# A change to a kernel

A Trainium2 kernel in Tile for eight cores. Each change is traced through the code before it is run; then its result is given, and at the end why.

## The reference

~~~python
import jax, jax.numpy as jnp
from jax import lax
import numpy as np
D_MODEL = 1024
BATCH = 1
SEQ = 1024
DEPTH = 1
CHUNK = 128
GM_GROUPS = 8
GM_WIDTH = 512
GM_GROUP_DIM = GM_WIDTH // GM_GROUPS
N_HEADS = 8
N_KV_HEADS = 2
HEAD_DIM = 64
Q_PER_KV = N_HEADS // N_KV_HEADS
Q_WIDTH = N_HEADS * HEAD_DIM
KV_WIDTH = N_KV_HEADS * HEAD_DIM
WINDOW = 128
BLOCK = 128
N_BRANCH = 2
D_FF = ((-(-8 * D_MODEL // 3) + 255) // 256) * 256
IN_WIDTH = 2 * GM_WIDTH + Q_WIDTH + 2 * KV_WIDTH + N_BRANCH * D_MODEL
N_MOD = 6
EPS = 1e-6
NEG_INF = -1e30
kernel_name = "hybrid_gmlp_swa_alibi_adaln_encoder"
def rmsnorm(x, gain):
    xf = x.astype(jnp.float32)
    y = xf * lax.rsqrt(jnp.mean(xf * xf, axis=-1, keepdims=True) + EPS)
    return (y * gain.astype(jnp.float32)).astype(x.dtype)
def alibi_slopes():
    h = jnp.arange(1, N_HEADS + 1, dtype=jnp.float32)
    return jnp.exp2(-8.0 * h / N_HEADS)
def gmlp_branch(u, v, v_gain, w_s, b_s):
    b, s, _ = u.shape
    u = jax.nn.gelu(u)
    v = rmsnorm(jax.nn.gelu(v), v_gain)
    v = v.reshape(b, s // CHUNK, CHUNK, GM_GROUPS, GM_GROUP_DIM)
    mixed = jnp.einsum('gts,bnsgc->bntgc', w_s, v) + b_s.T[None, None, :, :, None]
    return u * mixed.reshape(b, s, GM_WIDTH)
def window_attention_branch(q, k, v, q_gain, k_gain, sink):
    b, s, _ = q.shape
    nb = s // BLOCK
    q = rmsnorm(q.reshape(b, s, N_HEADS, HEAD_DIM), q_gain)
    k = rmsnorm(k.reshape(b, s, N_KV_HEADS, HEAD_DIM), k_gain)
    v = v.reshape(b, s, N_KV_HEADS, HEAD_DIM)
    qb = q.reshape(b, nb, BLOCK, N_KV_HEADS, Q_PER_KV, HEAD_DIM)
    def band(t):
        tp = jnp.pad(t, ((0, 0), (BLOCK, BLOCK), (0, 0), (0, 0)))
        tp = tp.reshape(b, nb + 2, BLOCK, N_KV_HEADS, HEAD_DIM)
        return jnp.concatenate([tp[:, :-2], tp[:, 1:-1], tp[:, 2:]], axis=2)
    kb, vb = band(k), band(v)
    logits = jnp.einsum('bnqkgd,bnskd->bnkgqs', qb, kb).astype(jnp.float32) * (HEAD_DIM ** -0.5)
    qi = jnp.arange(BLOCK)[:, None]
    kj = jnp.arange(3 * BLOCK)[None, :]
    dist = jnp.abs(kj - BLOCK - qi)
    kpos = jnp.arange(nb)[:, None] * BLOCK - BLOCK + jnp.arange(3 * BLOCK)[None, :]
    valid = (dist <= WINDOW)[None] & ((kpos >= 0) & (kpos < s))[:, None, :]
    slopes = alibi_slopes().reshape(N_KV_HEADS, Q_PER_KV)
    bias = -slopes[:, :, None, None] * dist.astype(jnp.float32)[None, None]
    logits = jnp.where(valid[None, :, None, None], logits + bias[None, None], NEG_INF)
    sink_logit = jnp.broadcast_to(
        sink.astype(jnp.float32).reshape(1, 1, N_KV_HEADS, Q_PER_KV, 1, 1),
        logits.shape[:-1] + (1,))
    probs = jax.nn.softmax(jnp.concatenate([logits, sink_logit], axis=-1), axis=-1)[..., :-1]
    out = jnp.einsum('bnkgqs,bnskd->bnqkgd', probs.astype(vb.dtype), vb)
    return out.reshape(b, s, Q_WIDTH)
def hybrid_layer(x, c, w_ada, b_ada, norm1_g, w_in, gm_v_g, gm_w_s, gm_b_s,
                 q_norm_g, k_norm_g, attn_sink, w_a, w_b, w_o, norm2_g,
                 w_ffn_in, w_ffn_out):
    mod = jax.nn.silu(c) @ w_ada + b_ada
    sh1, sc1, gt1, sh2, sc2, gt2 = jnp.split(mod[:, None, :], N_MOD, axis=-1)
    h = rmsnorm(x, norm1_g) * (1.0 + sc1) + sh1
    z = h @ w_in
    cuts = np.cumsum([GM_WIDTH, GM_WIDTH, Q_WIDTH, KV_WIDTH, KV_WIDTH, D_MODEL]).tolist()
    u, v, q, k, va, gate_a, gate_b = jnp.split(z, cuts, axis=-1)
    a_out = gmlp_branch(u, v, gm_v_g, gm_w_s, gm_b_s) @ w_a
    b_out = window_attention_branch(q, k, va, q_norm_g, k_norm_g, attn_sink) @ w_b
    merged = jax.nn.sigmoid(gate_a) * a_out + jax.nn.sigmoid(gate_b) * b_out
    x = x + gt1 * (merged @ w_o)
    h2 = rmsnorm(x, norm2_g) * (1.0 + sc2) + sh2
    f_gate, f_up = jnp.split(h2 @ w_ffn_in, 2, axis=-1)
    x = x + gt2 * ((jax.nn.silu(f_gate) * f_up) @ w_ffn_out)
    return x
def setup_float32(seed: int = 0) -> dict:
    key = jax.random.key(0)
    ks = jax.random.split(key, 20)
    f32 = jnp.float32
    def nrm(k, shape, scale):
        return jax.random.normal(k, shape, f32) * scale
    def gain(k, shape):
        return 1.0 + 0.02 * jax.random.normal(k, shape, f32)
    L, D = DEPTH, D_MODEL
    return {
        "x": nrm(ks[0], (BATCH, SEQ, D), 1.0),
        "c": nrm(ks[1], (BATCH, D), 1.0),
        "w_ada": nrm(ks[2], (L, D, N_MOD * D), 0.5 * D ** -0.5),
        "b_ada": nrm(ks[3], (L, N_MOD * D), 0.02),
        "norm1_g": gain(ks[4], (L, D)),
        "w_in": nrm(ks[5], (L, D, IN_WIDTH), D ** -0.5),
        "gm_v_g": gain(ks[6], (L, GM_WIDTH)),
        "gm_w_s": nrm(ks[7], (L, GM_GROUPS, CHUNK, CHUNK), CHUNK ** -0.5),
        "gm_b_s": gain(ks[8], (L, GM_GROUPS, CHUNK)),
        "q_norm_g": gain(ks[9], (L, HEAD_DIM)),
        "k_norm_g": gain(ks[10], (L, HEAD_DIM)),
        "attn_sink": nrm(ks[11], (L, N_HEADS), 0.5),
        "w_a": nrm(ks[12], (L, GM_WIDTH, D), GM_WIDTH ** -0.5),
        "w_b": nrm(ks[13], (L, Q_WIDTH, D), Q_WIDTH ** -0.5),
        "w_o": nrm(ks[14], (L, D, D), D ** -0.5),
        "norm2_g": gain(ks[15], (L, D)),
        "w_ffn_in": nrm(ks[16], (L, D, 2 * D_FF), D ** -0.5),
        "w_ffn_out": nrm(ks[17], (L, D_FF, D), D_FF ** -0.5),
    }
def reference_float32(x, c, w_ada, b_ada, norm1_g, w_in, gm_v_g, gm_w_s, gm_b_s,
              q_norm_g, k_norm_g, attn_sink, w_a, w_b, w_o, norm2_g,
              w_ffn_in, w_ffn_out):
    for l in range(DEPTH):
        x = hybrid_layer(x, c, w_ada[l], b_ada[l], norm1_g[l], w_in[l], gm_v_g[l],
                         gm_w_s[l], gm_b_s[l], q_norm_g[l], k_norm_g[l], attn_sink[l],
                         w_a[l], w_b[l], w_o[l], norm2_g[l], w_ffn_in[l], w_ffn_out[l])
    return x
_drawn_inputs = setup_float32
def setup_float32(seed=0):
    import zlib
    import numpy as np
    out = dict(_drawn_inputs(seed))
    spreads = {}
    factors = {'b_ada': 2.792,
     'norm1_g': 8.0,
     'gm_v_g': 8.0,
     'gm_b_s': 8.0,
     'q_norm_g': 8.0,
     'k_norm_g': 8.0,
     'attn_sink': 8.0,
     'norm2_g': 8.0}
    for name, (base, spread) in spreads.items():
        noise = np.random.default_rng([zlib.crc32(name.encode()), seed]).standard_normal(out[name].shape)
        drawn = base * np.exp(spread * noise) if base else spread * noise
        out[name] = __import__('jax').numpy.asarray(drawn.astype(out[name].dtype))
    for name, factor in factors.items():
        out[name] = (out[name] * factor).astype(out[name].dtype)
    return out
def setup_inputs():
    return {k: jnp.asarray(v).astype(jnp.bfloat16) for k, v in setup_float32(0).items()}
def reference(**inputs):
    out = reference_float32(**{k: v.astype(jnp.float32) for k, v in inputs.items()})
    return jax.tree.map(lambda v: v.astype(jnp.bfloat16), out)
~~~

## The kernel

This version passes the check below.

~~~python
import numpy as np
import ml_dtypes
import concourse.bass as bass
import concourse.tile as tile
from concourse import mybir
from concourse.masks import make_identity
from concourse.replica_groups import logical_to_physical_core_id as l2p
from concourse.libnrt import get_dma_mask_from_physical, CoreAddress
F32 = mybir.dt.float32
BF = mybir.dt.bfloat16
ALU = mybir.AluOpType
AF = mybir.ActivationFunctionType
ET = mybir.EngineType
MUL, ADD, MIN, POW = ALU.mult, ALU.add, ALU.min, ALU.pow
EPS = 1e-6
NFT = 11
PIECES = ((0, 0, 256), (0, 256, 256), (1, 0, 256), (1, 256, 256))
def input_shard_spec():
    return {
        "x": (None, ("core_a", "core_b"), None),
        "c": (None, ("core_a", "core_b", "hbm")),
        "w_ada": (None, ("core_a", "core_b", "hbm"), None),
        "gm_v_g": (None, "hbm"),
        "gm_w_s": (None, "hbm", None, None),
        "gm_b_s": (None, "hbm", None),
        "attn_sink": (None, "hbm"),
        "w_a": (None, None, "hbm"),
        "w_b": (None, None, "hbm"),
        "w_o": (None, "hbm", None),
        "w_ffn_out": (None, "hbm", None),
    }
def route(arm, dst_rank):
    base = arm.logical - arm.logical % 8
    to = l2p(base + dst_rank, arm.node_id_4)
    a = CoreAddress.from_physical(to)
    return dict(pid=a.pnc, routing_id=a.rid, dma_engine_mask=get_dma_mask_from_physical(arm.pa.phys, to))
def bias_table():
    tab = np.zeros((8, 128, 768), np.float32)
    for b in range(8):
        p0 = b - b % 2
        sc = 1.0 if b % 2 == 0 else 1.0 / 16
        q = np.arange(128)[:, None]
        s = np.arange(128)[None, :]
        for i in range(2):
            for kk in range(3):
                kb, qb = p0 - 1 + i + kk, p0 + i
                dist = np.abs(kb * 128 + s - qb * 128 - q)
                ok = (dist <= 128) & (0 <= kb < 8)
                tab[b, :, i * 384 + kk * 128:i * 384 + kk * 128 + 128] = np.where(ok, dist * sc, 1e30)
    return tab.reshape(1024, 768).astype(ml_dtypes.bfloat16)
def kernel(tc, ins, outs):
    nc = tc.nc
    V, S, G, PE, SP = nc.vector, nc.scalar, nc.gpsimd, nc.tensor, nc.sync
    out = outs[0]
    tab = nc.inline_tensor(bias_table(), name="bias_base")
    loads = []
    def after(d, other):
        tc.add_manual_dep(d.ins, other.ins.name, mybir.DependencyInfo(mybir.DependencyClass.Sync, mybir.DependencyReason.DATA), reason="queue depth")
    def load(dst, src, depth=3, dep=None):
        d = SP.dma_start(out=dst, in_=src)
        if dep is not None:
            after(d, dep)
        elif depth and len(loads) >= depth:
            after(d, loads[-depth])
        loads.append(d)
        return d
    def small(dst, src):
        SP.dma_start(out=dst, in_=src)
    with tc.sbuf_pool(name="sb", bufs=1) as sb, tc.sbuf_pool(name="wk", bufs=2) as wk, \
            tc.psum_pool(name="ps", bufs=8) as pp, \
            tc.manual_schedule(engines={ET.PE, ET.DVE, ET.Activation, ET.Pool, ET.SP}):
        def T(name, shape, dt=BF, on=None):
            return sb.tile(shape, dt, name=name, tag=on or name)
        def bank(shape, dt=F32):
            return pp.tile(shape, dt, name="bank", tag="bank")
        cs = T("cs", [128, 1]); ada1 = T("ada1", [128, 2048]); ada2 = T("ada2", [128, 4096])
        xs = T("xs", [128, 2, 1024])
        wqkv = T("wqkv", [128, 8, 384]); wv = T("wv", [128, 8, 256]); wu = T("wu", [128, 8, 256])
        wga = T("wga", [128, 8, 512]); wgb = T("wgb", [128, 8, 512])
        ws = T("ws", [128, 4, 128]); wsT = T("wsT", [128, 4, 128])
        base = T("base", [128, 768]); bias = T("bias", [128, 4, 768])
        wa = T("wa", [128, 4, 512]); wb = T("wb", [128, 4, 512]); wo = T("wo", [128, 4, 1024])
        wfi = [T(f"wfi{c}", [128, 2, 8, 512]) for c in range(2)]
        wfos = []
        pack = T("pack", [66, 128]); sink = T("sink", [128, 4]); vgain = T("vgain", [128, 256])
        bsb = T("bsb", [128, 2, 128])
        all1 = T("all1", [128, 8, 16], F32); all2 = T("all2", [128, 8, 32], F32)
        kv = T("kv", [128, 4, 192])
        svx = T("svx", [128, 2], F32); svr = T("svr", [128, 2], F32)
        ina = T("ina", [128, 2, 2, 128]); inb = T("inb", [128, 2, 2, 128])
        inar = T("inar", [128, 2, 2, 128]); inbr = T("inbr", [128, 2, 2, 128])
        prx = T("prx", [128, 2, 8, 128])
        erx = T("erx", [128, 2, 512])
        gat = [T(f"gat{q}", [128, 8, n]) for q, (blk, c0, n) in enumerate(PIECES)]
        xT = T("xT", [128, 2, 8, 128]); hT = T("hT", [128, 8, 256])
        w_ada = ins["w_ada"][0]
        small(xs[:, 0, :], ins["x"][0, 0:128, :])
        small(cs[:], ins["c"][0, :].unsqueeze(1))
        S.dma_start(out=ada1[:], in_=w_ada[:, 0:2048])
        small(xs[:, 1, :], ins["x"][0, 128:256, :])
        rows = [(pack[0:48, :], ins["b_ada"][0, :].rearrange("(k p) -> k p", p=128))]
        for i, nm in enumerate(("norm1_g", "norm2_g")):
            rows.append((pack[48 + 8 * i:56 + 8 * i, :], ins[nm][0, :].rearrange("(k p) -> k p", p=128)))
        for i, nm in enumerate(("q_norm_g", "k_norm_g")):
            rows.append((pack[64 + i:65 + i, :].rearrange("p (d n) -> p d n", d=2), ins[nm][0:1, :].unsqueeze(1).to_broadcast([1, 2, 64])))
        rows.append((sink[:], ins["attn_sink"][0, :].partition_broadcast(128)))
        pid = SP.partition_id()
        h = pid % 2
        warm = T("warm", [128, 512])
        V.memset(warm[:], 0.0)
        ones = T("ones", [128, 1])
        V.memset(ones[:], 1.0)
        onesf = T("onesf", [128, 128], F32)
        V.memset(onesf[:], 1.0)
        oneb = T("oneb", [128, 128])
        V.memset(oneb[:], 1.0)
        nhalf = T("nhalf", [128, 12], F32)
        V.memset(nhalf[:], -0.5)
        idf = T("idf", [128, 128], F32); idb = T("idb", [128, 128])
        make_identity(nc, idf[:])
        V.tensor_copy(idb[:], idf[:])
        tiny = T("tiny", [128, 1], F32)
        S.activation(tiny[:], nhalf[:, 0:1], AF.Gelu_apprx_tanh)
        wt = bank([128, 512])
        def heat(n):
            for _ in range(n):
                PE.matmul(wt[:], warm[:, 0:128], warm[:], start=True, stop=True)
        heat(8)
        with tc.collective(replica_groups=[list(range(8))], sems=20,
                           shared_outs=[t[:] for t in (all1, all2, svr, inar, inbr, prx, erx, *gat)] + [kv[:, 0, :], kv[:, 3, :]]) as cc:
            sem = list(cc.sems)
            hp = G.partition_id() % 2
            nsem = [0]
            def newsem():
                nsem[0] += 1
                return sem[nsem[0] - 1]
            def p2p(*pairs, wait=True):
                ss = [newsem() for _ in pairs]
                for arm in tc.SwitchCoreId([ET.Pool], n=128):
                    for (dst, src), s in zip(pairs, ss):
                        cc.remote_dma(dst, src, remote_sem=s, **route(arm, arm.logical % 8 ^ 1))
                def got():
                    for (dst, src), s in zip(pairs, ss):
                        cc.wait_inc(s, 16, acquire=[dst])
                return got() if wait else got
            def hops(arm, src_rank):
                return bin(get_dma_mask_from_physical(l2p(arm.logical - arm.logical % 8 + src_rank, arm.node_id_4), arm.pa.phys)).count("1")
            th = T("th", [128, 1], F32); thc = T("thc", [128, 1], F32); cb = T("cb", [128, 1])
            S.activation(th[:], cs[:], AF.Tanh, scale=0.5)
            for dst, src in rows:
                S.dma_start(out=dst, in_=src)
            V.tensor_scalar(thc[:], th[:], 0.5, 0.5, MUL, ADD)
            V.tensor_tensor(cb[:], thc[:], cs[:], MUL)
            xh = T("xh", [128, 2, 1024])
            ss = T("ssx", [128, 2, 2], F32); sm = T("smx", [128, 2], F32); rs = T("rsx", [128, 2], F32)
            def sumsq(i):
                S.activation(xh[:, i, 0:512], xs[:, i, 0:512], AF.Square, scale=1.0 / 32, accum_out=ss[:, i, 0:1])
                V.tensor_tensor_reduce(xh[:, i, 512:1024], xs[:, i, 512:1024], xs[:, i, 512:1024], 1.0 / 1024, EPS, MUL, ADD, accum_out=ss[:, i, 1:2])
            def rstd(i):
                V.tensor_tensor(sm[:, i:i + 1], ss[:, i, 0:1], ss[:, i, 1:2], ADD)
                G.tensor_tensor(rs[:, i:i + 1], sm[:, i:i + 1], nhalf[:, 0:1], POW)
            xr = [bank([128, 8, 128], BF) for _ in range(2)]
            xp = [bank([128, 8, 128], BF) for _ in range(2)]
            def xtrans(dst, src, i):
                for k in range(8):
                    PE.transpose(dst[i][:, k, :], src[:, i, k * 128:k * 128 + 128], idb[:])
            def gemv(w, n):
                m = bank([128, n])
                for j in range(n):
                    PE.matmul(m[:, j:j + 1], w[:, j * 128:j * 128 + 128], cb[:], start=True, stop=True)
                return m
            def spread(m, every, n, name):
                part = T("gm" + name, [128, n], F32)
                d = V.tensor_copy(part[:], m[:])
                sm_ = newsem()
                inc = cc.remote_dma_broadcast_einops(every[:], part[:], remote_sem=sm_, repeat="R p f -> S p R f")
                return d, lambda: cc.wait_inc(sm_, inc, acquire=[every[:]])
            def gather_mod(every, n, bias_, name):
                t = T("md" + name, [128, n], F32)
                V.tensor_reduce(t[:], every[:].rearrange("p r f -> p f r"), mybir.AxisListType.X, ADD)
                V.tensor_tensor(t[:], t[:], bias_, ADD)
                return t
            def xnorm(i):
                V.tensor_scalar(xh[:, i, :], xs[:, i, :], rs[:, i:i + 1], None, MUL)
            sumsq(0)
            rstd(0)
            xtrans(xr, xs, 0)
            xnorm(0)
            m1 = gemv(ada1, 16)
            sent1, got1 = spread(m1, all1, 16, "1")
            sumsq(1)
            rstd(1)
            xtrans(xp, xh, 0)
            xtrans(xr, xs, 1)
            pk = bank([128, 66], BF)
            PE.transpose(pk[:], pack[:], idb[0:66, 0:66])
            vec = T("vec", [128, 66], F32)
            V.tensor_copy(vec[:], pk[:])
            for c in (8, 32):
                V.tensor_scalar(vec[:, c:c + 8], vec[:, c:c + 8], 1.0, None, ADD)
            got1()
            w_in = ins["w_in"][0].rearrange("(k p) n -> p k n", p=128)
            load(wqkv[:, 0:4, 0:256], w_in[:, 0:4, bass.ds(1024 + h * 256, 256)], depth=0)
            def load_kv(k0, dep=None):
                for j in (0, 1):
                    load(wqkv[:, k0:k0 + 4, 256 + j * 64:320 + j * 64], w_in[:, k0:k0 + 4, bass.ds(1536 + j * 128 + h * 64, 64)], depth=0, dep=dep)
            load_kv(0)
            load(wqkv[:, 4:8, 0:256], w_in[:, 4:8, bass.ds(1024 + h * 256, 256)], dep=sent1)
            load_kv(4)
            load(base[:], tab[bass.ds(pid * 128, 128), :], depth=0)
            load(wv[:, 0:4, :], w_in[:, 0:4, bass.ds(512 + h * 256, 256)], depth=0)
            load(wv[:, 4:8, :], w_in[:, 4:8, bass.ds(512 + h * 256, 256)])
            load(wu[:, 0:4, :], w_in[:, 0:4, bass.ds(h * 256, 256)])
            load(wu[:, 4:8, :], w_in[:, 4:8, bass.ds(h * 256, 256)])
            smalls = []
            smalls.append((vgain[:], ins["gm_v_g"][0, :].partition_broadcast(128)))
            for par in (0, 1):
                smalls.append((bsb[par * 64:par * 64 + 64, :, :], ins["gm_b_s"][0].rearrange("(gp par) t -> par gp t", par=2)[par].partition_broadcast(64)))
            for w, col in ((wga, 1792), (wgb, 2816)):
                for k0 in (0, 2, 4, 6):
                    load(w[:, k0:k0 + 2, :], w_in[:, k0:k0 + 2, bass.ds(col + h * 512, 512)])
                    if smalls:
                        small(*smalls.pop(0))
                if w is wga:
                    load(ws[:], ins["gm_w_s"][0].rearrange("g t s -> t g s"))
            for k in range(0, 4096, 1024):
                load(ada2[:, k:k + 1024], w_ada[:, 2048 + k:3072 + k])
            for w, nm in ((wa, "w_a"), (wb, "w_b")):
                r = ins[nm][0]
                load(w[:, 0:2, :], r[bass.ds(h * 256, 256), :].rearrange("(k p) n -> p k n", p=128))
                load(w[:, 2:4, :], r[bass.ds(256 - h * 256, 256), :].rearrange("(k p) n -> p k n", p=128))
            for k in range(4):
                load(wo[:, k, :], ins["w_o"][0, k * 128:k * 128 + 128, :])
            w_fi = ins["w_ffn_in"][0].rearrange("(k p) n -> p k n", p=128)
            fi = lambda gu, c: w_fi[:, :, bass.ds(h * 1408 + gu * 2816 + c * 512, 512 if c < 2 else 384)]
            def load_fi(c):
                for k0 in (0, 2, 4, 6):
                    for gu in (0, 1):
                        load(wfi[c][:, gu, k0:k0 + 2, :], fi(gu, c)[:, k0:k0 + 2, :])
            def load_fi2():
                for gu, on in enumerate(("ada2", "wqkv")):
                    w = T(f"wfi2{gu}", [128, 8, 384], on=on)
                    wfi2.append(w)
                    for k0, k1 in ((0, 3), (3, 6), (6, 8)):
                        load(w[:, k0:k1, :], fi(gu, 2)[:, k0:k1, :])
            wfi2 = []
            def load_fo():
                places = ((0, 2, "xs"), (2, 2, "xh"), (4, 2, "ada1"), (6, 2, "wv"), (8, 2, "wu"), (10, 1, "hT"))
                ws_ = [T(f"wfo{f0}", [128, nf, 1024], on=on) for f0, nf, on in places]
                for c0, off in ((512, 512 - h * 512), (0, h * 512)):
                    for w, (f0, nf, on) in zip(ws_, places):
                        src = ins["w_ffn_out"][0, f0 * 128:(f0 + nf) * 128, :].rearrange("(f p) n -> p f n", p=128)
                        load(w[:, :, c0:c0 + 512], src[:, :, bass.ds(off, 512)])
                for w, (f0, nf, on) in zip(ws_, places):
                    wfos.extend(w[:, f, :] for f in range(nf))
            load_fi(0)
            load_fi(1)
            md1 = gather_mod(all1, 16, vec[:, 0:16], "1")
            sh1 = md1[:, 0:8]
            a1 = T("a1", [128, 8], F32)
            xnorm(1)
            V.tensor_tensor(a1[:], md1[:, 8:16], vec[:, 48:56], MUL)
            heat(2)
            xtrans(xp, xh, 1)
            for k in range(8):
                for i in range(2):
                    if i == 0:
                        V.tensor_scalar(hT[:, k, 0:128], xp[0][:, k, :], a1[:, k:k + 1], sh1[:, k:k + 1], MUL, ADD)
                    else:
                        S.activation(hT[:, k, 128:256], xp[1][:, k, :], AF.Identity, bias=sh1[:, k:k + 1], scale=a1[:, k:k + 1])
            A = [bank([128, 384]) for _ in range(2)]
            VP = bank([128, 2, 256])
            def z_mm(out_, k, i, w):
                PE.matmul(out_, hT[:, k, i * 128:i * 128 + 128], w, start=k == 0, stop=k == 7)
            for k, i in [(0, 0), (1, 0)] + [(k + 2 * (1 - i), i) for k in range(6) for i in (1, 0)] + [(6, 1), (7, 1)]:
                z_mm(A[i][:], k, i, wqkv[:, k, :])
            uT = T("uT", [128, 2, 256])
            up = bank([128, 2, 256])
            qk = T("qk", [128, 2, 6, 64])
            ssk = T("ssk", [128, 2], F32); rk = T("rk", [128, 2], F32)
            ssq = T("ssq", [128, 2, 4], F32); rq = T("rq", [128, 2, 4], F32)
            gv = T("gv", [128, 2, 256]); vh = T("vh", [128, 2, 256])
            sqk = wk.tile([128, 2, 64], F32, name="sqk", bufs=1)
            sqq = [wk.tile([128, 4, 64], F32, name="sqq") for _ in range(2)]
            for i in range(2):
                S.activation(sqk[:, i, :], A[i][:, 256:320], AF.Square, scale=0.125, accum_out=ssk[:, i:i + 1])
            for i in range(2):
                S.activation(sqq[i][:], A[i][:, 0:256], AF.Square, scale=0.125)
            for i in range(2):
                S.activation(kv[:, 1 + i, 128:192], A[i][:, 320:384], AF.Copy)
            for j in range(4):
                V.tensor_scalar(bias[:, j, :], base[:], 2.0 ** -(j + 1), None, MUL)
            l2 = [T(f"l2{j}", [128, 385], F32) for j in range(4)]
            gqk = T("gqk", [128, 1], F32)
            V.scalar_tensor_tensor(gqk[:], vec[:, 64:65], -0.125, vec[:, 65:66], MUL, MUL)
            nsink = T("nsink", [128, 4], F32)
            V.tensor_scalar(nsink[:], sink[:], -1.0, None, MUL)
            for j in range(4):
                V.tensor_copy(l2[j][:, 384:385], nsink[:, j:j + 1])
            V.tensor_scalar(ssk[:], ssk[:], EPS, None, ADD)
            G.tensor_tensor(rk[:], ssk[:], nhalf[:, 0:2], POW)
            V.tensor_reduce(ssq[:, 0, :], sqq[0][:], mybir.AxisListType.X, ADD)
            for i in range(2):
                V.tensor_scalar(qk[:, i, 4:6, :], A[i][:, 256:320].unsqueeze(1).to_broadcast([128, 2, 64]), rk[:, i:i + 1], None, MUL)
            V.tensor_scalar(ssq[:, 0, :], ssq[:, 0, :], EPS, None, ADD)
            V.tensor_reduce(ssq[:, 1, :], sqq[1][:], mybir.AxisListType.X, ADD)
            V.tensor_scalar(ssq[:, 1, :], ssq[:, 1, :], EPS, None, ADD)
            for i in range(2):
                G.tensor_tensor(rq[:, i, :], ssq[:, i, :], nhalf[:, 0:4], POW)
            for j in range(2):
                S.activation(xT[:, j, :, :], xr[j][:], AF.Copy)
            tk = bank([128, 2, 128], BF)
            for i in range(2):
                for k in range(8):
                    if (i, k) == (1, 7):
                        for i2 in range(2):
                            PE.transpose(tk[:, i2, :], qk[:, i2, 4:6, :].rearrange("p a b -> p (a b)"), idb[:])
                    z_mm(VP[:, i, :], k, i, wv[:, k, :])
            V.tensor_copy(kv[:, 1:3, 0:128], tk[:])
            sh = newsem()
            for arm in tc.SwitchCoreId([ET.Pool], n=128):
                r = arm.logical % 8
                cc.remote_dma(kv[:, 3, :], kv[:, 1, :], remote_sem=sh, **route(arm, (r + 6) % 8))
                cc.remote_dma(kv[:, 0, :], kv[:, 2, :], remote_sem=sh, **route(arm, (r + 2) % 8))
                cc.wait_inc(sh, hops(arm, (r + 6) % 8) + hops(arm, (r + 2) % 8), acquire=[kv[:, 0, :], kv[:, 3, :]])
            S.activation(gv[:], VP[:], AF.Gelu_apprx_tanh)
            def vss(i):
                V.tensor_tensor_reduce(vh[:, i, :], gv[:, i, :], gv[:, i, :], 1.0, 0.0, MUL, ADD, accum_out=svx[:, i:i + 1])
            qT = T("qT", [128, 2, 2, 128])
            tq = bank([128, 2, 2, 128], BF)
            def qmul(i):
                V.tensor_tensor(qk[:, i, 0:4, :], A[i][:, 0:256].rearrange("p (a b) -> p a b", b=64), rq[:, i, :].unsqueeze(2).to_broadcast([128, 4, 64]), MUL)
            def qtrans(i):
                for hh in range(2):
                    PE.transpose(tq[:, i, hh, :], qk[:, i, 2 * hh:2 * hh + 2, :].rearrange("p a b -> p (a b)"), idb[:])
            def qevac(i):
                V.tensor_scalar(qT[:, i, :, :], tq[:, i, :, :], gqk[:, 0:1], None, MUL)
            qmul(0)
            for t in range(2):
                for k in range(8):
                    if (t, k) == (1, 4):
                        qtrans(0)
                    PE.matmul(up[:, t, :], wu[:, k, t * 128:t * 128 + 128], hT[:, k, :], start=k == 0, stop=k == 7)
            vss(0)
            qevac(0)
            vss(1)
            got_sv = p2p((svr[:], svx[:]), wait=False)
            qmul(1)
            S.activation(uT[:], up[:], AF.Gelu_apprx_tanh)
            S.activation(tiny[:], nhalf[:, 0:1], AF.Exp)
            got_sv()
            tg = [T("tga", [128, 2, 4, 128]), T("tgb", [128, 2, 4, 128])]
            def gate_mm(s, blk, gp=None, ts=range(4)):
                w = (wga, wgb)[s]
                gp = gp or bank([128, 4, 128])
                for t in ts:
                    for k in range(8):
                        PE.matmul(gp[:, t, :], w[:, k, t * 128:t * 128 + 128], hT[:, k, blk * 128:blk * 128 + 128], start=k == 0, stop=k == 7)
                return gp
            def gate(s, blk, gp=None, t0=0):
                S.activation(tg[s][:, blk, t0:4, :], (gp or gate_mm(s, blk))[:, t0:4, :], AF.Tanh, scale=0.5)
            svt = T("svt", [128, 2], F32); rv = T("rv", [128, 2], F32)
            pr = T("pr", [128, 2, 4, 385])
            mn = T("mn", [128, 2, 4], F32); den = T("den", [128, 2, 4], F32); rd = T("rd", [128, 2, 4], F32)
            pT = T("pT", [128, 2, 3, 4, 128])
            Ls = {}
            def logit(i, j):
                L = bank([128, 384])
                p0 = (j % 2) * 64
                PE.matmul(L[:], qT[p0:p0 + 64, i, j // 2, :], kv[p0:p0 + 64, i:i + 3, 0:128], start=True, stop=True)
                Ls[i, j] = L
            def smax(i, j):
                V.tensor_tensor_reduce(l2[j][:, 0:384], Ls[i, j][:], bias[:, j, i * 384:i * 384 + 384], 1.0, nsink[:, j:j + 1], ADD, MIN, accum_out=mn[:, i, j:j + 1])
                S.activation(pr[:, i, j, :], l2[j][:], AF.Exp, bias=mn[:, i, j:j + 1], scale=-1.0, accum_out=den[:, i, j:j + 1])
            def sdiv(i, j):
                V.reciprocal(rd[:, i, j:j + 1], den[:, i, j:j + 1])
                V.tensor_scalar(pr[:, i, j, 0:384], pr[:, i, j, 0:384], rd[:, i, j:j + 1], None, MUL)
            def ptrans(i):
                tps = []
                for hh in range(2):
                    tp = bank([128, 2, 3, 128], BF)
                    for jj in range(2):
                        for kb in range(3):
                            PE.transpose(tp[:, jj, kb, :], pr[:, i, 2 * hh + jj, kb * 128:kb * 128 + 128], idb[:])
                    tps.append(tp)
                return tps
            def pevac(i, hh, tps, eng):
                dst = pT[:, i, :, 2 * hh:2 * hh + 2, :].rearrange("p k j q -> p j k q")
                if eng is V:
                    V.tensor_copy(dst, tps[hh][:])
                else:
                    S.activation(dst, tps[hh][:], AF.Copy)
            def av_mm(i):
                O = bank([128, 2, 128])
                for par in range(2):
                    for kb in range(3):
                        PE.matmul(O[par * 64:par * 64 + 64, :, :], kv[:, i + kb, 128:192], pT[:, i, kb, par::2, :], start=kb == 0, stop=kb == 2)
                return O
            def av_send(i, O):
                V.tensor_copy(inb[:, i, :, :], O[:])
                return p2p((inbr[:, i, :, :], inb[:, i, :, :]), wait=False)
            ma = T("ma", [128, 2, 4, 128])
            mT = T("mT", [128, 2, 4, 128])
            def merge_mm(s, blk, t0, n):
                w, own, rcv = ((wa, ina, inar), (wb, inb, inbr))[s]
                ab = bank([128, n, 128])
                for t in range(n):
                    for k in range(4):
                        rhs = own[:, blk, k, :] if k < 2 else rcv[:, blk, k - 2, :]
                        PE.matmul(ab[:, t, :], w[:, k, (t0 + t) * 128:(t0 + t + 1) * 128], rhs, start=k == 0, stop=k == 3)
                return ab
            def merge_v(s, blk, t0, n, ab):
                dst = (ma, mT)[s][:, blk, t0:t0 + n, :]
                V.scalar_tensor_tensor(dst, tg[s][:, blk, t0:t0 + n, :], 1.0, ab[:], ADD, MUL)
                if s == 1:
                    V.tensor_tensor(dst, dst, ma[:, blk, t0:t0 + n, :], ADD)
            def merge(s, blk):
                n = 4 if s == 0 else 2
                for t0 in range(0, 4, n):
                    merge_v(s, blk, t0, n, merge_mm(s, blk, t0, n))
            for j in range(4):
                logit(0, j)
            qtrans(1)
            smax(0, 0)
            qevac(1)
            gate(0, 0)
            wsp = bank([128, 4, 128], BF)
            for g in range(4):
                PE.transpose(wsp[:, g, :], ws[:, g, :], idb[:])
            S.activation(wsT[:], wsp[:], AF.Copy)
            logit(1, 0)
            logit(1, 1)
            gp01 = gate_mm(0, 1)
            smax(0, 1)
            V.tensor_tensor(svt[:], svr[:], svx[:], ADD)
            V.tensor_scalar(svt[:], svt[:], 1.0 / 512, EPS, MUL, ADD)
            G.tensor_tensor(rv[:], svt[:], nhalf[:, 0:2], POW)
            smax(0, 2)
            for i in range(2):
                V.scalar_tensor_tensor(vh[:, i, :], gv[:, i, :], rv[:, i:i + 1], vgain[:], MUL, MUL)
            M = bank([128, 2, 2, 128])
            for i in range(2):
                for g in range(4):
                    PE.matmul(M[(g % 2) * 64:(g % 2) * 64 + 64, i, g // 2, :], vh[:, i, g * 64:g * 64 + 64], wsT[:, g, :], start=True, stop=True)
            gate(0, 1, gp01)
            sdiv(0, 0)
            smax(0, 3)
            ts = [wk.tile([128, 2, 128], F32, name="gm") for _ in range(2)]
            for i in range(2):
                V.tensor_tensor(ts[i][:], M[:, i, :, :], bsb[:], ADD)
            sdiv(0, 1)
            for i in range(2):
                V.tensor_tensor(ina[:, i, :, :], ts[i][:], uT[:, :, i * 128:i * 128 + 128], MUL)
            got_ina = p2p((inar[:], ina[:]), wait=False)
            sdiv(0, 2)
            sdiv(0, 3)
            gate(1, 0)
            smax(1, 0)
            logit(1, 2)
            logit(1, 3)
            m2 = gemv(ada2, 32)
            tps = ptrans(0)
            pevac(0, 0, tps, V)
            pevac(0, 1, tps, S)
            smax(1, 1)
            _, got2 = spread(m2, all2, 32, "2")
            got_ina()
            smax(1, 2)
            sdiv(1, 0)
            gp11 = gate_mm(1, 1, ts=(0, 1))
            S.activation(tg[1][:, 1, 0:2, :], gp11[:, 0:2, :], AF.Tanh, scale=0.5)
            O = av_mm(0)
            smax(1, 3)
            got_b0 = av_send(0, O)
            got2()
            sdiv(1, 1)
            sdiv(1, 2)
            sdiv(1, 3)
            merge(0, 0)
            merge(0, 1)
            tps = ptrans(1)
            pevac(1, 0, tps, V)
            pevac(1, 1, tps, S)
            md2 = gather_mod(all2, 32, vec[:, 16:48], "2")
            gt1h = T("gt1h", [128, 8], F32); a2 = T("a2", [128, 8], F32); gsel = T("gsel", [128, 4], F32)
            sh2 = md2[:, 8:16]
            V.tensor_scalar(gt1h[:], md2[:, 0:8], 0.5, None, MUL)
            V.tensor_tensor(a2[:], md2[:, 16:24], vec[:, 56:64], MUL)
            got_b0()
            merge_v(1, 0, 0, 2, merge_mm(1, 0, 0, 2))
            O = av_mm(1)
            got_b1 = av_send(1, O)
            merge_v(1, 0, 2, 2, merge_mm(1, 0, 2, 2))
            got_b1()
            load_fi2()
            load_fo()
            ptx = T("ptx", [128, 2, 8, 128])
            x1 = T("x1", [128, 2, 8, 128], on="wga")
            xa = T("xa", [128, 2, 8, 129], on="pr")
            hx = T("hx", [128, 2, 8, 129], on="pT")
            x1b = T("x1b", [128, 2, 4, 128])
            for blk in range(2):
                V.tensor_copy(hx[:, blk, :, 128], sh2)
                V.tensor_copy(xa[:, blk, :, 128], sh2)
            def wout(blk):
                po = [bank([128, 4, 128]) for _ in range(2)]
                for k0 in (0, 2):
                    for half in range(2):
                        for d in range(4):
                            for k in (k0, k0 + 1):
                                PE.matmul(po[half][:, d, :], wo[:, k, (half * 4 + d) * 128:(half * 4 + d + 1) * 128], mT[:, blk, k, :], start=k == 0 and d == 0, stop=k == 3 and d == 3)
                return po
            def wpost(blk, po):
                V.tensor_tensor(ptx[:, blk, 0:4, :], po[0][:], gt1h[:, 0:4].unsqueeze(2).to_broadcast([128, 4, 128]), MUL)
                for d in range(4, 8):
                    S.activation(ptx[:, blk, d, :], po[1][:, d - 4, :], AF.Copy, scale=gt1h[:, d:d + 1])
                p2p(*[(prx[:, blk, hf * 4:hf * 4 + 4, :], ptx[:, blk, hf * 4:hf * 4 + 4, :]) for hf in range(2)])
            rst = [T(f"rst{b}", [128, 128], F32) for b in range(2)]
            sq1s = []
            def xadd(blk):
                for hf in range(2):
                    sl = slice(hf * 4, hf * 4 + 4)
                    V.tensor_tensor(x1[:, blk, sl, :], ptx[:, blk, sl, :], xT[:, blk, sl, :], ADD)
            def fold(blk):
                sq1 = wk.tile([128, 8, 128], BF, name="sq1")
                sq1s.append(sq1)
                lo, hi = slice(0, 4), slice(4, 8)
                def add(sl):
                    V.tensor_tensor(x1[:, blk, sl, :], x1[:, blk, sl, :], prx[:, blk, sl, :], ADD)
                def xa_s(ds_):
                    for d in ds_:
                        S.activation(xa[:, blk, d, 0:128], x1[:, blk, d, :], AF.Copy, scale=a2[:, d:d + 1])
                def xa_v():
                    V.tensor_tensor(xa[:, blk, lo, 0:128], x1[:, blk, lo, :], a2[:, lo].unsqueeze(2).to_broadcast([128, 4, 128]), MUL)
                def square(sl):
                    S.activation(sq1[:, sl, :], x1[:, blk, sl, :], AF.Square)
                add(hi)
                if blk:
                    yield
                    square(hi)
                add(lo)
                if blk:
                    yield
                    square(lo)
                else:
                    xa_s(range(4, 8))
                xa_v()
                if blk:
                    yield
                    xa_s((4, 5))
                    yield
                    xa_s((6, 7))
                else:
                    square(slice(0, 8))
                G.tensor_copy(x1b[:, blk, :, :], x1[:, blk, bass.ds(hp * 4, 4), :])
                yield
            def stats(blk):
                st = bank([128, 1])
                for d in range(8):
                    PE.matmul(st[:], sq1s[blk][:, d, :], ones[:], start=d == 0, stop=d == 7)
                ms = wk.tile([128, 1], F32, name="ms2"); r2 = wk.tile([128, 1], F32, name="r2")
                V.tensor_scalar(ms[:], st[:], 1.0 / 1024, EPS, MUL, ADD)
                G.tensor_tensor(r2[:], ms[:], nhalf[:, 0:1], POW)
                return r2
            def diag(r2):
                dg = wk.tile([128, 128], F32, name="dg")
                V.tensor_scalar(dg[:], idf[:], r2[:, 0:1], None, MUL)
                return dg
            def norm_mm(dg):
                rp = bank([128, 128])
                PE.matmul(rp[:], onesf[:], dg[:], start=True, stop=True)
                return rp
            def norm(blk, rp):
                S.activation(rst[blk][:], rp[:], AF.Copy)
                for hf in range(2):
                    sl = slice(hf * 4, hf * 4 + 4)
                    V.tensor_tensor(hx[:, blk, sl, 0:128], xa[:, blk, sl, 0:128], rst[blk][:].unsqueeze(1).to_broadcast([128, 4, 128]), MUL)
            act = T("act", [128, 2, NFT, 128], on="bias")
            def ffn_in(blk, p, raw=False):
                gu = bank([128, 2, 129])
                for s in range(2):
                    w = wfi[p // 4][:, s, :, :] if p < 8 else wfi2[s]
                    for k in range(8):
                        PE.matmul(gu[:, s, :], w[:, k, (p % 4) * 128:(p % 4) * 128 + 128], (xa if raw else hx)[:, blk, k, :], start=k == 0, stop=k == 7)
                return gu
            todo = []
            def finish(keep=0):
                while len(todo) > keep:
                    blk, p, u, bu, sg = todo.pop(0)
                    V.scalar_tensor_tensor(act[:, blk, p, :], u, bu, sg[:], ADD, MUL)
            def ffn_act(blk, p, gu, raw=False):
                bg = wk.tile([128, 1], F32, name="bg", bufs=4)
                sg = wk.tile([128, 128], F32, name="sg", bufs=4)
                V.tensor_copy(bg[:], gu[:, 0, 128:129])
                g, u = gu[:, 0, 0:128], gu[:, 1, 0:128]
                if raw:
                    gr = wk.tile([128, 2, 128], F32, name="gr", bufs=3)
                    V.tensor_tensor(gr[:], gu[:, :, 0:128], rst[blk][:].unsqueeze(1).to_broadcast([128, 2, 128]), MUL)
                    g, u = gr[:, 0, :], gr[:, 1, :]
                S.activation(sg[:], g, AF.Silu, bias=bg[:, 0:1])
                todo.append((blk, p, u, gu[:, 1, 128:129], sg))
                finish(1)
            def residual(blk):
                tx = bank([128, 4, 128], BF)
                for d in range(4):
                    PE.transpose(tx[:, d, :], x1b[:, blk, d, :], idb[:])
                S.activation(x1t[:, blk, :], tx[:].rearrange("p a b -> p (a b)"), AF.Copy)
            def mm(blk, c0, n):
                op = bank([128, n])
                for f in range(NFT):
                    PE.matmul(op[:], act[:, blk, f, :], wfos[f][:, c0:c0 + n], start=f == 0, stop=f == NFT - 1)
                return op
            def ffn_out_other(blk):
                for c0 in (0, 256):
                    op = mm(blk, 512 + c0, 256)
                    S.activation(etx[:, blk, c0:c0 + 256], op[:], AF.Copy)
                    p2p((erx[:, blk, c0:c0 + 256], etx[:, blk, c0:c0 + 256]))
            def ffn_out_own(blk):
                bs = wk.tile([128, 512], F32, name="bs", bufs=1)
                for c0 in (0, 256):
                    sl = slice(c0, c0 + 256)
                    V.tensor_tensor(bs[:, sl], erx[:, blk, sl], gt2[:, sl], MUL)
                    V.tensor_tensor(bs[:, sl], bs[:, sl], x1t[:, blk, sl], ADD)
                for q, (b, c0, n) in enumerate(PIECES):
                    if b != blk:
                        continue
                    op = mm(blk, c0, n)
                    tm = wk.tile([128, 256], F32, name="tm")
                    V.tensor_tensor(tm[:, 0:n], op[:], gt2[:, c0:c0 + n], MUL)
                    V.tensor_tensor(gat[q][:, 0, :], tm[:, 0:n], bs[:, c0:c0 + n], ADD)
                mine = [(q, newsem()) for q, (b, c0, n) in enumerate(PIECES) if b == blk]
                for arm in tc.SwitchCoreId([ET.Pool], n=128):
                    r = arm.logical % 8
                    for q, s in mine:
                        if r:
                            cc.remote_dma(gat[q][:, r, :], gat[q][:, 0, :], remote_sem=s, **route(arm, 0))
                        else:
                            cc.wait_inc(s, sum(hops(arm, o) for o in range(1, 8)), acquire=[gat[q][:, 1:8, :]])
                for q, s in mine:
                    b, c0, n = PIECES[q]
                    dst = out[0].rearrange("(a b p) (hh c) -> b p a hh c", b=2, p=128, hh=2)[blk][:, :, :, c0:c0 + n]
                    src = gat[q][:].rearrange("p (a hh) c -> p a hh c", hh=2)
                    for hh in range(2):
                        SP.dma_start(out=dst[:, :, hh, :], in_=src[:, :, hh, :], cond=pid < 1)
            wpost(0, wout(0))
            merge_v(1, 1, 0, 2, merge_mm(1, 1, 0, 2))
            xadd(0)
            gate(1, 1, gate_mm(1, 1, gp11, (2, 3)), 2)
            S.activation(tiny[:], nhalf[:, 0:1], AF.Silu)
            merge_v(1, 1, 2, 2, merge_mm(1, 1, 2, 2))
            list(fold(0))
            po1 = wout(1)
            x1t = T("x1t", [128, 2, 512], on="tga")
            etx = T("etx", [128, 2, 512], on="tgb")
            gt2 = T("gt2", [128, 512], F32, on="mT")
            gus = [ffn_in(0, p, True) for p in range(2)]
            r20 = stats(0)
            gus += [ffn_in(0, p, True) for p in range(2, 4)]
            wpost(1, po1)
            dg0 = diag(r20)
            rp0 = norm_mm(dg0)
            xadd(1)
            gus += [ffn_in(0, p, True) for p in range(4, 5)]
            norm(0, rp0)
            for p in range(4):
                ffn_act(0, p, gus[p], True)
            ffn_act(0, 4, gus[4], True)
            pieces = fold(1)
            for p in range(5, 10):
                ffn_act(0, p, ffn_in(0, p))
                next(pieces, None)
            G.tensor_copy(gsel[:], md2[:, bass.ds(hp * 4 + 24, 4)])
            gu = ffn_in(0, 10)
            r21 = stats(1)
            ffn_act(0, 10, gu)
            gus = [ffn_in(1, p, True) for p in range(2)]
            rp1 = norm_mm(diag(r21))
            gus.append(ffn_in(1, 2, True))
            norm(1, rp1)
            gd = T("gd", [128, 4, 128], on="base")
            for p in range(NFT):
                ffn_act(1, p, gus[p] if p < 3 else ffn_in(1, p), p < 3)
                if p in (3, 4, 5, 6):
                    V.tensor_scalar(gd[:, p - 3, :], idb[:], gsel[:, p - 3:p - 2], None, MUL)
                if p == 7:
                    gb = bank([128, 4, 128])
                    PE.matmul(gb[:], oneb[:], gd[:], start=True, stop=True)
                    S.activation(gt2[:], gb[:].rearrange("p a b -> p (a b)"), AF.Copy)
                if p in (3, 4):
                    residual(p - 3)
                if p == 7:
                    finish()
                    ffn_out_other(0)
                    ffn_out_own(0)
            finish()
            ffn_out_other(1)
            ffn_out_own(1)
~~~

## The check

Each version is built for the chip and then run in the instruction-level simulator with its race detector on. The run must end, and the outputs must be finite and agree with the reference within bounds. A version can fail by a data race, a semaphore race, a deadlock, NaN or inf, wrong values, a read of memory that it has not written, or a refusal by the build. The simulator fills memory that was never written with NaN and refuses most reads of bytes that still belong to an earlier tile. Tile gives a tile its slot at its first write; tiles of one tag take their slots in the order in which the code first writes them, while other ready work may be reordered; a deadlock over slots is found when the kernel is built. The race detector takes semaphore waits and drains, with what follows from them, as order. Queue order serves between TensorE's matmuls and transposes, except in the row-tile case below; on another engine it does not order a compute instruction's write after an earlier compute instruction's read, whatever the distance. It also counts as data races, when nothing orders them, two engines on one PSUM bank and 32-partition quadrant, reads included; two matmuls from different row tiles of one tiling mode into one bank and quadrant; and two Pool instructions in which different Q7 cores both read or both write the same 16 partitions, the cores being counted from each operand's start partition. A wait on an engine's compute instruction covers its earlier compute instructions. Most reads of SBUF or PSUM bytes last written under another tensor's name are refused, padding included.

## Change 1, to the kernel above

~~~diff
--- before.py
+++ after.py
@@ -82,7 +82,7 @@
         wa = T("wa", [128, 4, 512]); wb = T("wb", [128, 4, 512]); wo = T("wo", [128, 4, 1024])
         wfi = [T(f"wfi{c}", [128, 2, 8, 512]) for c in range(2)]
         wfos = []
-        pack = T("pack", [66, 128]); sink = T("sink", [128, 4]); vgain = T("vgain", [128, 256])
+        pack = T("pack", [64, 128]); packq = T("packq", [2, 128]); sink = T("sink", [128, 4]); vgain = T("vgain", [128, 256])
         bsb = T("bsb", [128, 2, 128])
         all1 = T("all1", [128, 8, 16], F32); all2 = T("all2", [128, 8, 32], F32)
         kv = T("kv", [128, 4, 192])
@@ -94,16 +94,17 @@
         gat = [T(f"gat{q}", [128, 8, n]) for q, (blk, c0, n) in enumerate(PIECES)]
         xT = T("xT", [128, 2, 8, 128]); hT = T("hT", [128, 8, 256])
         w_ada = ins["w_ada"][0]
+        small(cs[:], ins["c"][0, :].unsqueeze(1))
         small(xs[:, 0, :], ins["x"][0, 0:128, :])
-        small(cs[:], ins["c"][0, :].unsqueeze(1))
         S.dma_start(out=ada1[:], in_=w_ada[:, 0:2048])
         small(xs[:, 1, :], ins["x"][0, 128:256, :])
         rows = [(pack[0:48, :], ins["b_ada"][0, :].rearrange("(k p) -> k p", p=128))]
         for i, nm in enumerate(("norm1_g", "norm2_g")):
             rows.append((pack[48 + 8 * i:56 + 8 * i, :], ins[nm][0, :].rearrange("(k p) -> k p", p=128)))
+        late = []
         for i, nm in enumerate(("q_norm_g", "k_norm_g")):
-            rows.append((pack[64 + i:65 + i, :].rearrange("p (d n) -> p d n", d=2), ins[nm][0:1, :].unsqueeze(1).to_broadcast([1, 2, 64])))
-        rows.append((sink[:], ins["attn_sink"][0, :].partition_broadcast(128)))
+            late.append((packq[i:i + 1, :].rearrange("p (d n) -> p d n", d=2), ins[nm][0:1, :].unsqueeze(1).to_broadcast([1, 2, 64])))
+        late.append((sink[:], ins["attn_sink"][0, :].partition_broadcast(128)))
         pid = SP.partition_id()
         h = pid % 2
         warm = T("warm", [128, 512])
@@ -147,8 +148,6 @@
                 return bin(get_dma_mask_from_physical(l2p(arm.logical - arm.logical % 8 + src_rank, arm.node_id_4), arm.pa.phys)).count("1")
             th = T("th", [128, 1], F32); thc = T("thc", [128, 1], F32); cb = T("cb", [128, 1])
             S.activation(th[:], cs[:], AF.Tanh, scale=0.5)
-            for dst, src in rows:
-                S.dma_start(out=dst, in_=src)
             V.tensor_scalar(thc[:], th[:], 0.5, 0.5, MUL, ADD)
             V.tensor_tensor(cb[:], thc[:], cs[:], MUL)
             xh = T("xh", [128, 2, 1024])
@@ -189,12 +188,14 @@
             m1 = gemv(ada1, 16)
             sent1, got1 = spread(m1, all1, 16, "1")
             sumsq(1)
+            for dst, src in late:
+                S.dma_start(out=dst, in_=src)
             rstd(1)
             xtrans(xp, xh, 0)
             xtrans(xr, xs, 1)
-            pk = bank([128, 66], BF)
-            PE.transpose(pk[:], pack[:], idb[0:66, 0:66])
-            vec = T("vec", [128, 66], F32)
+            pk = bank([128, 64], BF)
+            PE.transpose(pk[:], pack[:], idb[0:64, 0:64])
+            vec = T("vec", [128, 64], F32)
             V.tensor_copy(vec[:], pk[:])
             for c in (8, 32):
                 V.tensor_scalar(vec[:, c:c + 8], vec[:, c:c + 8], 1.0, None, ADD)
@@ -205,6 +206,8 @@
                 for j in (0, 1):
                     load(wqkv[:, k0:k0 + 4, 256 + j * 64:320 + j * 64], w_in[:, k0:k0 + 4, bass.ds(1536 + j * 128 + h * 64, 64)], depth=0, dep=dep)
             load_kv(0)
+            for dst, src in rows:
+                small(dst, src)
             load(wqkv[:, 4:8, 0:256], w_in[:, 4:8, bass.ds(1024 + h * 256, 256)], dep=sent1)
             load_kv(4)
             load(base[:], tab[bass.ds(pid * 128, 128), :], depth=0)
@@ -292,7 +295,11 @@
                 V.tensor_scalar(bias[:, j, :], base[:], 2.0 ** -(j + 1), None, MUL)
             l2 = [T(f"l2{j}", [128, 385], F32) for j in range(4)]
             gqk = T("gqk", [128, 1], F32)
-            V.scalar_tensor_tensor(gqk[:], vec[:, 64:65], -0.125, vec[:, 65:66], MUL, MUL)
+            pkq = bank([128, 2], BF)
+            PE.transpose(pkq[:], packq[:], idb[0:2, 0:2])
+            vecq = T("vecq", [128, 2], F32)
+            V.tensor_copy(vecq[:], pkq[:])
+            V.scalar_tensor_tensor(gqk[:], vecq[:, 0:1], -0.125, vecq[:, 1:2], MUL, MUL)
             nsink = T("nsink", [128, 4], F32)
             V.tensor_scalar(nsink[:], sink[:], -1.0, None, MUL)
             for j in range(4):
~~~

### Trace

1. Hunks in order.
   - Tile declarations: `pack` shrinks from [66, 128] to [64, 128]. A new `packq` [2, 128] bf16 gets its own tag.
   - First loads: the `cs` load now precedes the `xs[:, 0, :]` load on SP.
   - Lists: `rows` keeps three entries (pack 0:48, 48:56, 56:64). A new list `late` holds two `packq` rows and `sink`.
   - After `S.activation(th...)`: the Activation-queue loop that issued every `rows` DMA is removed.
   - After `sumsq(1)`: a loop issues the `late` DMAs on the Activation queue.
   - `pk` becomes [128, 64], its transpose uses `idb[0:64, 0:64]`, and `vec` becomes [128, 64].
   - After `load_kv(0)`: a loop issues `small(dst, src)` for `rows` on SP.
   - At `gqk`: a new bank `pkq` [128, 2] bf16, a transpose of `packq`, a copy to `vecq` [128, 2] fp32, and `gqk` formed from `vecq`.

2. Declarations and space. `pack` still reserves 256 bytes per partition. `packq` adds 256 bytes, and `vecq` adds 8 bytes before padding. Growth is small, so no sum is formed. The tile tags differ, so no slot is shared by these additions.

3. The swapped `cs` and `xs` loads. Each destination is a separate tile, each is read only after its own DMA, and neither load depends on the other. `xs[:, 0, :]` is first read by `sumsq(0)`, later in the text. The swap changes issue order only.

4. The row lists. The `rows` entries cover 0:48, 48:56 and 56:64, which is all 64 partitions of `pack`. The `late` entries cover `packq` rows 0 and 1, with the destination viewed as [1, 2, 64] and the source broadcast to [1, 2, 64]. The shapes match, and a source may repeat.

5. The removed loop. It was the writer of `pack` and `sink`. In the passing code it stands directly after `S.activation(th...)`, ahead of `PE.transpose(pk[:], pack[:], idb[0:66, 0:66])`, so that read took a dependency on those DMAs. `sink` moves to `late`, and its first read is `V.tensor_scalar(nsink[:], sink[:], ...)`, far below `late`. For `pack` the question is where the new writer stands relative to the transpose.

6. Order of text in the new version, from `m1`:
   - `m1 = gemv(ada1, 16)`, `spread(...)`, `sumsq(1)`
   - the `late` loop (packq row 0, packq row 1, sink)
   - `rstd(1)`, `xtrans(xp, xh, 0)`, `xtrans(xr, xs, 1)`
   - `pk = bank([128, 64], BF)`, then `PE.transpose(pk[:], pack[:], idb[0:64, 0:64])`
   - `V.tensor_copy(vec[:], pk[:])` and the two `vec[:, c:c + 8]` adds for c = 8 and 32
   - `got1()`
   - the first `wqkv` load, `load_kv(0)`
   - `for dst, src in rows: small(dst, src)`
   
   The transpose comes before the loop. The writes of `pack` come after its only read.

7. Does anything earlier write `pack`? The `rows.append` lines only store (dst, src) pairs and issue nothing. `small` issues when called, and its earlier calls are for `cs` and `xs`. No memset names `pack`. At the transpose, zero of its 64 partitions have been written.

8. Could the dependency tracking still put the DMAs first? Dependencies follow the access history as instructions are recorded. The transpose is recorded when `pack` has no writer, so no read-after-write edge exists. The later three DMAs see an earlier reader and take a write-after-read edge: they wait for the transpose. The PE, DVE, Activation, Pool and SP engines are under `tc.manual_schedule`, and the edge points from read to write in any case. The read therefore precedes the write on every schedule.

9. Consequence. The transpose reads 64 × 128 bf16 elements of `pack` that were never written, and the tile has not even had its first write, which is when it receives its slot. If it were carried on, `vec` would be NaN, then `md1`, `a1` and `hT`. The access itself is the first event, met before any value is used.

10. The `vec` indices. Uses are `vec[:, 0:16]`, `16:48`, `48:56`, `56:64`, and the adds at 8:16 and 32:40. All are within 64. Columns 64 and 65 were used only by `gqk`, which now reads `vecq`. No index is out of bounds.

11. The new transpose. `packq` [2, 128] with identity [2, 2] gives a [128, 2] bf16 output, as transposes write the input dtype. The Trainium skill's PSUM page says such a transpose writes pairs as aligned words; two elements at unit step from the bank start fill one word, so both land at their own address. `packq` is written in `late`, well before this read under the same name, so this half of the split closes.

12. Banks. `pkq` sits in tag `bank` with 8 slots. At its first write the live ones are `xr[0]`, `xr[1]` (read later by `S.activation(xT...)`) and `A[0]`, `A[1]`; `xp` ends with the `hT` writes. `VP` and `up` are first written after `pkq`. That is 4 + 1, then `VP`, `tk` and `up` follow: 8 at most, and `pkq` frees after `vecq`. There is no cycle over slots.

13. `gqk` operands. `vecq[:, 0:1]` and `vecq[:, 1:2]` are [128, 1] fp32 SBUF operands starting at partition 0, like the old columns.

14. Semaphores. No collective semaphore is added or moved. The `rows` DMAs use `small`, which does not append to `loads`, so the depth-3 chain is unchanged.

15. Weighing. The `packq` split, bank count and index changes close. The `pack` half fails on every schedule, because `PE.transpose(pk[:], pack[:], ...)` is recorded before the only lines that write `pack`. The forecast is a read of memory never written. NaN in later tiles would be the downstream sign, and a refusal at build over a tile without a slot is a less likely form of the same fault.

Verdict before the run: it reads memory that it has not written, or goes out of bounds (chance of passing: 3 in 100).

### Result

The version produced NaN or inf.

~~~text
concourse.bass_interp.WorkerFailure: Worker process crashed during simulation: 1 (exit code 1), 2 (exit code 1), 3 (exit code 1), 4 (exit code 1), 5 (exit code 1), 6 (exit code 1), 7 (exit code 1), 8 (exit code 1)
Worker 1 raised bass_rust.NonfiniteError: bank_254 has 8192 nan elements, 100%
(The other workers' errors are in this exception's `raised`, and on stderr.)
~~~

## Trying a fix

Steps 6 to 8 of the trace found this fault: `PE.transpose(pk[:], pack[:], ...)` is recorded before the only writers of `pack`. The message's 8192 elements are the 128 × 64 of `pk`, likely `bank_254`, NaN at 100%. The repair moves the transpose and its `vec` lines below the `rows` loop.

~~~diff
--- before.py
+++ after.py
@@ -194,10 +194,4 @@
             xtrans(xp, xh, 0)
             xtrans(xr, xs, 1)
-            pk = bank([128, 64], BF)
-            PE.transpose(pk[:], pack[:], idb[0:64, 0:64])
-            vec = T("vec", [128, 64], F32)
-            V.tensor_copy(vec[:], pk[:])
-            for c in (8, 32):
-                V.tensor_scalar(vec[:, c:c + 8], vec[:, c:c + 8], 1.0, None, ADD)
             got1()
             w_in = ins["w_in"][0].rearrange("(k p) n -> p k n", p=128)
@@ -209,4 +203,10 @@
             for dst, src in rows:
                 small(dst, src)
+            pk = bank([128, 64], BF)
+            PE.transpose(pk[:], pack[:], idb[0:64, 0:64])
+            vec = T("vec", [128, 64], F32)
+            V.tensor_copy(vec[:], pk[:])
+            for c in (8, 32):
+                V.tensor_scalar(vec[:, c:c + 8], vec[:, c:c + 8], 1.0, None, ADD)
             load(wqkv[:, 4:8, 0:256], w_in[:, 4:8, bass.ds(1024 + h * 256, 256)], dep=sent1)
             load_kv(4)
~~~

The transpose now follows all three writes of `pack` and waits for them. Only SP loads and the declaration `got1()` are crossed, so the order on PE and DVE stays, and `sent1` still precedes the `vec` copy. The `rows` loads wait for no compute, so no cycle arises. The extra bank `pkq` is freed by the `vecq` copy, and the eight slots should suffice. Chance of passing: 90 in 100.

The patched version passed the check.

The run confirms that the transpose now reads written rows and that the `packq` split and bank `pkq` pass with it; the patched version was not run on a chip. The patch cures the fault and keeps the whole change, with the SP issue order unaltered; what it adds is the transpose's wait for the loads of `pack`. Calling the `rows` loop before the transpose would be another place to mend.

## Why change 1 failed

A read takes an order only from writes recorded before it; a load recorded afterwards can only follow that read. The rule comes from code order, and the check's statement on NaN fill gives the symptom. Before the change, the removed Activation-queue loop loaded `pack` ahead of its transpose.

A chip would be harmed too (not run): the transpose would take stale SBUF bytes as `b_ada` and the norm gains, and `vec` feeds `md1`, `a1` and later `md2`. The printed order shows this, so the objection is not the checker's alone.

The trace in hindsight. The forecast of a read of unwritten memory was right. Steps 6 to 8 decided it, and the pass of the patched version bears them out.

Step 12's sum is incomplete, though its bound holds: "`VP`, `tk` and `up` follow: 8 at most" leaves out `tq`, first written by `qtrans(0)` inside the `up` loop. The names come to nine; in code order the copies to `xT` end `xr` and the copy to `vecq` ends `pkq` before `VP` is written. The patched version keeps these banks, so its pass bears out that there is no deadlock over slots.

Step 15's doubt about a build refusal is settled: the kernel built, and the NaN appeared at run time, likely in the transpose's own output bank. Step 9 expected the access itself to be the first event; the simulator did not refuse the read, and what it reported was the NaN in a bank. The runs showed no second fault.

To carry over. When a change moves a tile's loads to another queue or a later place, check that every load is still issued in the code before the first read of the bytes that it fills; with the load recorded after the read, the dependency points the wrong way.
